# A change to a kernel

A Trainium2 kernel in raw Bass. Each change is traced through the code before it is run; then its result is given, and at the end why.

## The inputs

From the reference program:

~~~python
D_MODEL = 1024
BATCH = 1
SEQ = 256
DEPTH = 2
N_A_LAYERS = DEPTH // 2
N_B_LAYERS = DEPTH - N_A_LAYERS
D_FF = 2816
A_HEADS = 8
A_KEY_DIM = 128
A_VAL_DIM = D_MODEL // A_HEADS
A_FORGET_DIM = A_HEADS * A_KEY_DIM
A_VAL_WIDTH = A_HEADS * A_VAL_DIM
A_IN_WIDTH = 2 * A_FORGET_DIM + 2 * A_VAL_WIDTH
A_CHUNK = 64
B_WINDOWS = (128, 512, 2048)
B_DILATIONS = (1, 4, 16)
B_GROUPS = 3
B_HEADS = 16
B_HEAD_DIM = D_MODEL // B_HEADS
B_QKV_WIDTH = B_GROUPS * B_HEADS * B_HEAD_DIM
B_BLOCK = 128
NUM_BUCKETS = 32
MAX_DISTANCE = 2048
EPS = 1e-6
N_A_LAYERS_2 = DEPTH // 2
N_B_LAYERS_2 = DEPTH - N_A_LAYERS_2
HEAD_DIM = 64
SB_HEADS = D_MODEL // HEAD_DIM
SWA_Q_HEADS = D_MODEL // HEAD_DIM
SWA_KV_HEADS = 4
SWA_GROUP = SWA_Q_HEADS // SWA_KV_HEADS
WINDOW = 128
Q_BLOCK = 128
ROPE_THETA = 10000.0
RMS_EPS = 1e-6
FFN_RES_SCALE = 0.5
_drawn_inputs = setup_inputs
def setup_inputs(seed=0):
    out = dict(first_inputs(seed))
    for name, value in second_inputs(seed + 1).items():
        if name != "x":
            out[name + "_2"] = value
    return out
def setup_inputs(seed=0):
    import zlib
    import numpy as np
    out = dict(_drawn_inputs(seed))
    spreads = {}
    factors = {'k_gain': 3.381,
     'b_q_gain': 3.607,
     'ffn1_norm_2': 6.31,
     'mix_norm_2': 4.928,
     'ffn2_norm_2': 7.312,
     'kv_norm_2': 8.0,
     'swa_sinks_2': 166.074,
     'final_norm_2': 23.987}
    for name, (base, spread) in spreads.items():
        noise = np.random.default_rng([zlib.crc32(name.encode()), seed]).standard_normal(out[name].shape)
        drawn = base * np.exp(spread * noise) if base else spread * noise
        out[name] = __import__('jax').numpy.asarray(drawn.astype(out[name].dtype))
    for name, factor in factors.items():
        out[name] = (out[name] * factor).astype(out[name].dtype)
    return out
~~~

## The kernel

This version passes the check below. Parts that the changes do not touch are left out, as marked.

~~~python
from contextlib import ExitStack
import numpy as np
import concourse.bass as bass
from concourse import mybir
ALU = mybir.AluOpType
ACT = mybir.ActivationFunctionType
AX = mybir.AxisListType
F32 = mybir.dt.float32
F32R = mybir.dt.float32r
I32 = mybir.dt.int32
P = 128
T = 256
# ... lines 13 to 15 left out
FC = FF // P
# ... lines 17 to 23 left out
HEADS = 16
HD = 64
GROUPS = 3
# ... lines 27 to 30 left out
QKV = GROUPS * HEADS * HD
SWAPPED = 1
A_HEADS = 8
LEVELS = 8
KV_HEADS = 4
# ... lines 36 to 57 left out
def constants():
# ... lines 59 to 65 left out
    put("blk64", (i[:, None] // HD == i[None, :] // HD).astype(np.float32))
# ... lines 67 to 69 left out
    for t in range(P):
        if t % HD < HD // 2:
            rot[t + HD // 2, t] = -1.0
        else:
            rot[t - HD // 2, t] = 1.0
    put("rot", rot)
    for half in range(2):
        put(f"dup{half}", (i[:, None] == HD * half + i[None, :] % HD).astype(np.float32))
# ... lines 78 to 86 left out
    half = HD // 2
# ... lines 88 to 100 left out
def build_program(nc, io, upto=None):
    ctx = ExitStack()
    def sb(name, shape, dt=F32, stack=ctx):
        return stack.enter_context(nc.sbuf_tensor(name, shape, dt))
    def sem(name):
        return ctx.enter_context(nc.semaphore(name))
# ... lines 107 to 132 left out
    GAIN = {}
    rows = 0
    for name, n in (("norm_gain", 6 * KC), ("kv_norm", KC), ("ffn1_norm_2", 2 * KC), ("mix_norm_2", 2 * KC),
                    ("ffn2_norm_2", 2 * KC), ("kv_norm_2", KC), ("final_norm_2", KC)):
        GAIN[name] = rows
        rows += n
    GAIN_ROWS = rows
# ... lines 140 to 173 left out
    ROW = 3 * P
    REPEAT = P // HEADS
# ... lines 176 to 219 left out
    region = ExitStack()
# ... lines 221 to 229 left out
    kdup = sb("kdup", [P, KV_HEADS, T], F32, region)
    v2 = sb("v2", [P, 2, KV_HEADS * HD], F32, region)
# ... lines 232 to 240 left out
    ps = ctx.enter_context(nc.psum_tensor("ps", [P, 8, 2 * T], F32))
# ... lines 242 to 244 left out
    BANK_LAST = 3
# ... lines 246 to 254 left out
    evac_done = sem("evac_done")
# ... lines 256 to 311 left out
    def bank_of(fill):
        return ps[:, fill % 2, :]
    def pair(ap):
        return ap.rearrange("p (c t) -> p c t", c=2)
    def r_of(e):
        return r[:, e % 2:e % 2 + 1, :].broadcast_to([P, 2, T])
# ... lines 318 to 327 left out
    before = dict(zip(order[1:], order))
    slot0 = lambda n: (n, n // 2, n % 2, kinds[n])
    FIRST_ROWS = GAIN["kv_norm"]
    LATE_LOADS = len(GAIN) - 1 + 5
    region = ExitStack()
# ... lines 333 to 364 left out
    HG_SCORES = 3
# ... lines 366 to 380 left out
    def hg_cols(hd):
        return slice(T * (hd % 2), T * (hd % 2 + 1))
# ... lines 383 to 388 left out
    region = ExitStack()
# ... lines 390 to 392 left out
    dl_v = sb("dl_v", [P, 2, GROUPS, T // P, 4 * HD], F32, region)
# ... lines 394 to 410 left out
        sem(n) for n in ("dl_scored", "dl_biased", "dl_neg", "dl_exp", "dl_rd", "dl_sc0", "dl_sc1")]
# ... lines 412 to 417 left out
    DL_OUT = 6
# ... lines 419 to 431 left out
        return t // DL_UNIT, t % DL_UNIT, t % DL_UNIT >= 2 * GROUPS
    def dl_qk_number(t):
        u, j, _ = dl_slot(t)
        return 2 * GROUPS * u + min(j, 2 * GROUPS)
    def dl_blocks(ap, keys):
        at0 = 0 if keys == T else GROUPS * T
        return ap[:, at0:at0 + GROUPS * keys].rearrange("p (g k) -> p g k", g=GROUPS)
    dl_ps = ps[:, DL_BANK:DL_BANK + 3, :].rearrange("p b n -> p (b n)")[:, 0:3 * GROUPS * P]
    def dl_scores(keys):
        at0 = 0 if keys == T else T
        return ps[:, DL_BANK:DL_BANK + GROUPS, at0:at0 + keys]
    def dl_rows(a, g):
# ... lines 444 to 450 stand in the diff
    sk_sp = sb("sk_sp", [P, 6 * T], F32, region)
    sk_w = sb("sk_w", [P, 4, 6 * T], F32, region)
    sk_oT = [sb(f"sk_oT{n}", [P, KC, T], F32R, region) for n in range(2)]
    sk_mask = sb("sk_mask", [P, P], F32R, region)
    sk_ident = sb("sk_ident", [P, P], F32R, region)
    region.close()
# ... lines 457 to 463 stand in the diff
    SK_TICKS = SK_SLOTS + NPAIR
    SK_BANK, SK_OUT = 2, 6
    sk_all = ps[:, SK_BANK:SK_BANK + 4, :].rearrange("p b n -> p (b n)")[:, T:7 * T]
    def sk_first(ap, odd):
        return ap[:, T + 2 * T * odd:3 * T + 2 * T * odd].rearrange("p (a t) -> p a t", a=2)
    def sk_second(ap, odd):
        return ap[:, 5 * T * odd:5 * T * odd + T].rearrange("p (a t) -> p a t", a=2)
    def sk_scores_at(t):
        return [u for u in range(SK_UNITS) if t == 2 * u + 2]
    def sk_sums_at(t):
        return [u for u in range(SK_UNITS) if t == 2 * u + 4]
    def sk_values_at(t):
        return [u for u in range(SK_UNITS) if t == SK_QK + u + 1]
    kv_rope_in = sem("kv_rope_in")
    kv_rot, kv_cos, kv_sin, kv_sum, kv_dup, kv_dupd = [
        sem(n) for n in ("kv_rot", "kv_cos", "kv_sin", "kv_sum", "kv_dup", "kv_dupd")]
    KV_ROT, KV_DUP = 6, 5
    def rope_of(which):
        return rope[:, which:which + 1, :].broadcast_to([P, 2, T])
# ... lines 483 to 489 stand in the diff
    sw_max, sw_nmax, sw_sum, sw_sink, sw_den, sw_rcp = [
        sb(n, [P, 2, 2, 4], F32, region) for n in ("sw_max", "sw_nmax", "sw_sum", "sw_sink", "sw_den", "sw_rcp")]
    sw_oT = [sb(f"sw_oT{n}", [P, KC, T], F32R, region) for n in range(2)]
# ... lines 493 to 505 stand in the diff
    sw_turn = ps[:, SW_BANK:SW_BANK + 3, :].rearrange("p b n -> p (b n)")
    def sw_keys0(ap, a):
        return ap[:, T * a:T * (a + 1)]
    def sw_keys1(ap, a):
        return ap[:, 4 * T + P * a:4 * T + P * (a + 1)]
    def sw_at(t, offset):
        return [u for u in range(SW_UNITS) if u + offset == t]
    block = ctx.enter_context(nc.Block())
    @block.sync
    def _(sp):
        sp.dma_start(x_in[:, :, :], io["x"].rearrange("b (t p) d -> p (b t) d", p=P)).then_inc(x_arrived, 16)
        def load(n, n2, par, kind, source):
# ... lines 518 to 536 left out
        def twos(name, col, skip=0, count=None):
            st = {**stages[name], "base": stages[name]["base"] + 2 * skip}
            w, first = col
            take = columns(w)
            with sp.Fori(0, (count or st["count"]) // 2) as i:
                for j in range(2):
                    load(*at(st, i, j), "k8", take(2 * W2 * i + (first + W2 * j)))
# ... lines 544 to 551 left out
        def two_units(name, sources):
            st = stages[name]
            per = len(sources)
            with sp.Fori(0, HEADS // 8) as v:
                for j, (w, first) in enumerate(2 * sources):
                    load(*at(st, per * v + j // 2, j % 2), "k8", columns(w)(2 * W2 * v + (first + W2 * (j // per))))
        def units(name, sources):
            st = stages[name]
            per = len(sources)
            with sp.Fori(0, HEADS // 4) as u:
                for j, (w, first) in enumerate(sources):
                    load(*at(st, per // 2 * u + j // 2, j % 2), "k8", columns(w)(W2 * u + first))
# ... lines 564 to 588 left out
    def _(pe):
        pe.sem_inc(slot_done, 2)
        pe.sem_inc(first_half_done, 2)
        def products(n, n2, par, kind, hi, lo, fill, bank, wait_x=None, mid=None):
            pe.wait_ge(evac_done, fill + 1)
            k = 0
            total = sum(chunks for _, _, chunks in HALVES[kind])
            for half, (_, _, chunks) in enumerate(HALVES[kind]):
                pe.wait_ge(lo_done, 2 * n + half + 5)
                for k in range(k, k + chunks):
                    if wait_x:
                        pe.wait_ge(wait_x[0], wait_x[1] + k + 1)
                    for m in range(2):
                        out = ps[:, bank, T * m:T * (m + 1)]
                        w = slice(W2 * k + P * m, W2 * k + P * (m + 1))
                        nc.tensor.matmul(out, whi[:, par, w], hi[:, k, :], start=k == 0 and m == 0, stop=False)
                        nc.tensor.matmul(out, whi[:, par, w], lo[:, k, :], start=False, stop=False)
                        mm = nc.tensor.matmul(out, wlo[:, par, w], hi[:, k, :], start=False, stop=k == total - 1 and m == 1)
                k += 1
                if half == 0:
                    mm.then_inc(first_half_done, 1)
                    if mid:
                        mid()
            mm.then_inc(slot_done, 1)
        def value_products(n, n2, par, kind, hi, lo, fill, bank, mid=None):
            pe.wait_ge(evac_done, fill + 1)
            k = 0
            total = sum(chunks for _, _, chunks in HALVES[kind])
            for half, (_, _, chunks) in enumerate(HALVES[kind]):
                pe.wait_ge(lo_done, 2 * n + half + 5)
                for k in range(k, k + chunks):
                    for tt in range(T // P):
                        out, tok = ps[:, bank, W2 * tt:W2 * (tt + 1)], slice(P * tt, P * (tt + 1))
                        w = slice(W2 * k, W2 * (k + 1))
                        nc.tensor.matmul(out, hi[:, k, tok], whi[:, par, w], start=k == 0 and tt == 0, stop=False)
                        nc.tensor.matmul(out, hi[:, k, tok], wlo[:, par, w], start=False, stop=False)
                        mm = nc.tensor.matmul(out, lo[:, k, tok], whi[:, par, w], start=False, stop=k == total - 1 and tt == 1)
                k += 1
                if half == 0:
                    mm.then_inc(first_half_done, 1)
                    if mid:
                        mid()
            mm.then_inc(slot_done, 1)
        def wide_products(n, n2, par, kind, moving, fill, bank, waits, first=True, last=True, chunk0=0, mid=None):
            if first:
                pe.wait_ge(evac_done, fill + 1)
            k = 0
            total = sum(chunks for _, _, chunks in HALVES[kind])
            for half, (_, _, chunks) in enumerate(HALVES[kind]):
                pe.wait_ge(lo_done, 2 * n + half + 5)
                for k in range(k, k + chunks):
# ... lines 640 to 642 left out
                    for m in range(2):
                        out = ps[:, bank + m, :]
                        w = slice(W2 * k + P * m, W2 * k + P * (m + 1))
                        nc.tensor.matmul(out, whi[:, par, w], both, start=first and k == 0, stop=False)
                        mm = nc.tensor.matmul(out[:, 0:T], wlo[:, par, w], both[:, 0:T], start=False, stop=last and k == total - 1)
                k += 1
                if half == 0:
                    mm.then_inc(first_half_done, 1)
                    if mid:
                        mid()
            mm.then_inc(slot_done, 1)
# ... lines 654 to 657 left out
        def ffn(f):
# ... lines 659 to 668 left out
            with pe.Fori(0, NPAIR // 2) as i:
                for m in range(2):
                    for j in range(2):
# ... lines 672 to 674 left out
                        wide_products(*at(st, 2 * i + m, j), "k11", hT, st["fill"] + m + 2 * i, DOWN_BANKS[m], waits,
                                      first=j == 0, last=j == 1, chunk0=FC // 2 * j)
        def out_slot(name, m, oT, o_base, mid):
            st = stages[name]
            n, par, banks = st["base"] + m, m % 2, OUT_BANKS[name]
            def chunk(k, c):
                out, w = ps[:, banks[c // 2], T * (c % 2):T * (c % 2 + 1)], slice(D * (k % 2) + P * c, D * (k % 2) + P * (c + 1))
# ... lines 682 to 684 left out
            if m == 0:
                pe.wait_ge(evac_done, st["fill"] + 2)
            for half in range(2):
# ... lines 688 to 690 left out
                if m < NPAIR - 1:
                    for c in range(KC):
                        mm = chunk(k, c)
                    if half == 0:
                        mm.then_inc(first_half_done, 1)
                        mid()
            if m == NPAIR - 1:
                mid()
                for c in range(KC):
# ... lines 700 to 702 left out
                    mm = chunk(2 * m + 1, c)
                    if c % 2 and c < KC - 1:
                        mm.then_inc(out_ready, 1)
            mm.then_inc(slot_done, 1)
        def hgrn():
# ... lines 708 to 711 left out
            def late(t):
# ... lines 713 to 719 left out
                for hd in hg_heads(t, 4):
                    par, col = hd // 2 % 2, slice(P * (hd % 2), P * (hd % 2 + 1))
                    pe.wait_ge(hg_sm, LEVELS * (hd + 1))
                    pe.wait_ge(hg_Pcr, hd + 1)
                    pe.wait_ge(evac_done, st["fill"] + 3 * (hd // 2) + 2 + 3)
# ... lines 725 to 732 left out
                for hd in hg_heads(t, 3):
                    par, first = hd // 2 % 2, T * (hd % 2)
# ... lines 735 to 739 left out
                    for half in range(2):
                        tok = slice(P * half, P * (half + 1))
                        for level in range(LEVELS - 1):
                            at0 = P * level + P // 2 * half
                            nc.tensor.matmul(hg_all[:, at0:at0 + P // 2], hg_E[:, hd % 2, level, tok], hg_half(hg_E[:, hd % 2, level, tok], level, 1),
                                             start=True, stop=True)
                        own = slice(first + P * half, first + P * (half + 1))
# ... lines 747 to 750 left out
            for t in range(HG_TICKS):
# ... lines 752 to 762 left out
                if t == 0:
# ... lines 764 to 770 left out
                    for g in range(GROUPS):
                        mm = nc.tensor.matmul(ps[:, HG_SCORES + g, 0:ROW], rbx8[:, P * g:P * (g + 1)], onehot[:, ROW * g:ROW * (g + 1)],
                                              start=True, stop=True)
                    mm.then_inc(bias_made, 1)
                late(t)
        def dil():
            st, e, ek = stages["dil"], reads["dil"], reads["dil"] - 1
            def steps(point):
# ... lines 779 to 788 left out
                for two in dl_due(point, DL_PV):
                    u, c = divmod(two, 2)
                    pe.wait_ge(dl_PTd, 2 * two + 2)
                    pe.wait_ge(evac_done, st["fill"] + DL_UNIT * u + DL_UNIT - 1 + 3)
                    if c == 0 and u:
                        pe.wait_ge(o_ready, 8 + 2 * u)
                    for g in range(GROUPS):
                        for tile in range(2):
                            for odd in range(2):
                                v = dl_v[:, u % 2, g, tile, HD * (2 * c + odd):HD * (2 * c + odd + 1)]
                                at0, n = (T * g, T) if tile == 0 else (GROUPS * T + P * g, P)
                                mm = nc.tensor.matmul(ps[HD * odd:HD * (odd + 1), DL_OUT, T * (c + 1) - n:T * (c + 1)], v,
                                                      dl_PT[:, odd, at0:at0 + n], start=g == 0 and tile == 0 and c == 0,
                                                      stop=g == GROUPS - 1 and tile == 1, tile_position=(0, HD * odd), skip_group_check=True)
                    mm.then_inc(dl_pv, 1)
# ... lines 804 to 816 left out
                for hd in dl_due(point, DL_SCORES):
                    u, a = divmod(hd, 4)
# ... lines 819 to 823 left out
                    first = T * (a // 2)
                    for groups in ((0, SWAPPED), (2,)):
                        for tile, keys in ((1, T), (0, P)):
                            for g in groups:
                                rows = dl_rows(a, g)
                                mm = nc.tensor.matmul(dl_scores(keys)[:, g, :], dl_q[rows, g, first + P * tile:first + P * (tile + 1)],
                                                      dl_k[rows, u % 2, g, first:first + keys], start=True, stop=True,
                                                      tile_position=(rows.start, 0))
                    mm.then_inc(dl_scored, 1)
# ... lines 833 to 850 left out
        def stick():
            st, e = stages["stick"], reads["stick"]
            def early(t):
                for u in sk_sums_at(t):
                    pe.wait_ge(sk_spd, u + 1)
                    for odd in range(2):
                        nc.tensor.matmul(sk_second(sk_all, odd), const("neg_suffix"), sk_second(sk_sp, odd),
                                         start=False, stop=True, skip_group_check=True)
                        nc.tensor.matmul(sk_first(sk_all, odd), const("neg_suffix"), sk_first(sk_sp, odd),
                                         start=False, stop=False, skip_group_check=True)
                        mm = nc.tensor.matmul(sk_first(sk_all, odd)[:, :, P:T], const("neg_ones"), sk_second(sk_sp, odd),
                                              start=False, stop=True, skip_group_check=True)
                    mm.then_inc(sk_sum, 1)
            def late(t):
                for u in sk_scores_at(t):
                    pe.wait_ge(evac_done, st["fill"] + 2 * u + 1 + 3)
                    if u:
                        pe.wait_ge(sk_wr, u)
# ... lines 869 to 880 stand in the diff
                    mm.then_inc(sk_z, 1)
                for u in sk_values_at(t):
                    pe.wait_ge(sk_wr, u + 1)
                    pe.wait_ge(evac_done, st["fill"] + SK_QK + u + 3)
                    if u:
                        pe.wait_ge(o_ready, 16 + 2 * u)
                    for c in range(2):
                        for tile, weights in enumerate((sk_first, sk_second)):
                            for odd in range(2):
                                w = weights(sk_w[:, u, :], odd)[:, c, :]
                                mm = nc.tensor.matmul(ps[HD * odd:HD * (odd + 1), SK_OUT, T * c + P * tile:T * (c + 1)],
                                                      sk_v[:, u % 2, tile, HD * (2 * c + odd):HD * (2 * c + odd + 1)], w,
                                                      start=c == 0 and tile == 0, stop=tile == 1, tile_position=(0, HD * odd),
                                                      skip_group_check=True)
                    mm.then_inc(sk_pv, 1)
# ... lines 896 to 909 left out
        def swa_kv():
# ... lines 911 to 917 left out
            pe.wait_ge(evac_done, st["fill"] + 3)
# ... lines 919 to 924 left out
        def swa():
            st, e = stages["swa"], reads["swa"]
            def early(t):
                for u in sw_at(t, 1):
                    pe.wait_ge(evac_done, st["fill"] + u + 3)
# ... lines 930 to 934 left out
                for u in sw_at(t, 3):
                    pe.wait_ge(sw_sc0, u + 1)
                    pe.wait_ge(sw_sc1, u + 1)
# ... lines 938 to 943 left out
                    tr.then_inc(sw_turned, 1)
            def late(t):
                for u in sw_at(t, 3):
                    pe.wait_ge(sw_PTd, u + 1)
                    if u:
                        pe.wait_ge(o_ready, 24 + 2 * u)
                    pe.wait_ge(sw_sin, min(u + 3, SW_UNITS))
                    for c in range(2):
                        for tile, probs in enumerate((sw_keys0, sw_keys1)):
                            for odd in range(2):
                                mm = nc.tensor.matmul(ps[HD * odd:HD * (odd + 1), SW_OUT, T * c + P * tile:T * (c + 1)],
                                                      v2[:, tile, HD * u:HD * (u + 1)], probs(sw_PT, 2 * c + odd),
                                                      start=c == 0 and tile == 0, stop=tile == 1, tile_position=(0, HD * odd),
                                                      skip_group_check=True)
                    mm.then_inc(sw_pv, 1)
                for u in sw_at(t, 1):
                    pe.wait_ge(sw_qr, u + 1)
                    if u > 1:
# ... lines 962 to 972 stand in the diff
            for t in range(SW_TICKS):
                if t < SW_UNITS:
                    n = st["base"] + t
                    products(n, n // 2, n % 2, "k8", xg_hi, xg_lo, st["fill"] + t, t % 2,
                             wait_x=(xg_ready, g_before[e]) if t == 0 else None, mid=lambda: early(t))
                    if t == 0:
                        sum_squares(e)
                else:
                    out_slot("swa_out", t - SW_UNITS, sw_oT, 24, lambda: early(t))
                late(t)
        pe.wait_ge(const_in, 16)
        pe.wait_ge(rows_arrived, 16)
# ... lines 985 to 1013 left out
        for t in range(T // P):
            for c in range(2):
                mm = nc.tensor.matmul(ps[:, BANK_LAST, t:t + 1], acc[:, T * c + P * t:T * c + P * (t + 1)], ones[:, 0:1],
                                      start=c == 0, stop=c == 1)
        mm.then_inc(ss_ready, 1)
    @block.scalar
    def _(act):
        own = CONST_AT["blk64"][0]
        act.dma_start(cst[:, 0:own], io["consts"][:, 0:own]).then_inc(const_in, 16)
        rows = lambda name, n: bass.AP(io[name].tensor, 0, [[P, n], [1, P]])
        act.dma_start(rows_in[0:FIRST_ROWS, :], rows("norm_gain", FIRST_ROWS)).then_inc(rows_arrived, 16)
# ... lines 1025 to 1034 left out
        def high_x(e, m, fill):
            act.wait_ge(evac_done, fill + 3)
# ... lines 1037 to 1055 left out
        def ffn(f):
            st = stages[f"up{f}"]
            def body(i):
                p = FPAIRS * f + i
                split_high(*ahead_of(st, i, 0), (0,))
                first = isinstance(i, int) and i == 0
                act.wait_ge(slot_done, at(st, i, 0)[0] + 3)
                act.wait_ge(gr_done, p + 1)
                nc.scalar.activation(pair(gate[:, :]), wide(UP_BANKS[0], 0), ACT.Copy).then_inc(gate_copied, 1)
                split_high(*ahead_of(st, i, 0), (1,))
                if first:
# ... lines 1067 to 1076 left out
                nc.scalar.activation(pair(h[:, :]), wide(UP_BANKS[1], 0), ACT.Copy).then_inc(h_copied, 1)
                split_high(*ahead_of(st, i, 1), (1,))
                act.wait_ge(h_made, p + 1)
                nc.scalar.activation(hidden(i, 0), pair(h[:, :]), ACT.Copy).then_inc(hhi_done, 1)
# ... lines 1081 to 1092 left out
        def hgrn():
# ... lines 1094 to 1119 left out
            def store_bias(g, quarter):
                rows = REPEAT // 2
                act.dma_start(bass.AP(bias_dram.tensor, HEADS * P * ROW * g + rows * ROW * quarter, [[4 * rows * ROW, P], [ROW, rows], [1, ROW]]),
                              bias_rows[:, g:g + 1, :].broadcast_to([P, rows, ROW])).then_inc(bias_stored, 16)
            at_mask = CONST_AT["hg_mask"][0]
            act.dma_start(hg_mask[:, :, :].rearrange("p l t -> p (l t)"), io["consts"][:, at_mask:at_mask + (LEVELS - 1) * P]).then_inc(hg_mask_in, 16)
            for t in range(HG_TICKS):
# ... lines 1127 to 1132 left out
                if t < HG_SLOTS:
# ... lines 1134 to 1142 left out
                    if j != 2:
                        act.wait_ge(evac_done, st["fill"] + t + 3)
# ... lines 1145 to 1164 left out
                    if j == 1:
# ... lines 1166 to 1175 left out
                        for a in range(2):
                            cols = slice(T * a, T * (a + 1))
# ... lines 1178 to 1187 left out
        def dil():
# ... lines 1189 to 1192 left out
            def steps(point):
                slot = dl_projected(point)
                if slot is not None and not dl_slot(slot)[2]:
# ... lines 1196 to 1199 left out
                    nc.scalar.activation(dl_rr[:, :], ps[:, BANK_SUM, :], ACT.Ln, scale=1.0 / HD, bias=eps[:, :]).then_inc(dl_ln, 1)
                    act.wait_ge(dl_ln, n + 1)
                    nc.scalar.activation(dl_rr[:, :], dl_rr[:, :], ACT.Exp, scale=-0.5).then_inc(dl_rrd, 1)
                for two in dl_due(point, DL_PV):
                    u, c = divmod(two, 2)
# ... lines 1205 to 1212 left out
                for hd in dl_due(point, DL_SCORES):
                    act.wait_ge(dl_neg, hd + 1)
                    S = dl_S[:, hd % 2, :]
                    for tile, keys in ((1, T), (0, P)):
                        ex = nc.scalar.activation(dl_blocks(S, keys), dl_blocks(S, keys), ACT.Exp, bias=dl_nmax[:, hd % 2, tile:tile + 1],
# ... lines 1218 to 1221 left out
            def squared(t):
                n = dl_qk_number(t)
                act.wait_ge(evac_done, st["fill"] + t + 3)
# ... lines 1225 to 1246 left out
        def stick():
            st = stages["stick"]
            def early(t):
                for u in sk_sums_at(t):
                    act.wait_ge(sk_sum, u + 1)
                    nc.scalar.activation(sk_w[:, u, :], sk_all, ACT.Exp).then_inc(sk_wr, 1)
            def late(t):
                for u in sk_scores_at(t):
# ... lines 1255 to 1257 left out
                    nc.scalar.activation(sk_e[:, :], sk_all, ACT.Abs).then_inc(sk_abs, 1)
# ... lines 1259 to 1278 left out
        def swa_kv():
# ... lines 1280 to 1290 left out
            nc.scalar.activation(flat(kdup[:, :, :]), ps[:, KV_DUP:KV_DUP + 2, :].rearrange("p b n -> p (b n)"), ACT.Copy).then_inc(kv_dupd, 1)
        def swa():
            st = stages["swa"]
            def early(t):
                for u in sw_at(t, 3):
                    act.wait_ge(sw_turned, u + 1)
                    if u:
                        act.wait_ge(sw_pv, u)
                    nc.scalar.activation(sw_PT[:, :], sw_turn, ACT.Copy).then_inc(sw_PTd, 1)
            def late(t):
                for u in sw_at(t, 3):
                    act.wait_ge(sw_pv, u + 1)
                    nc.scalar.activation(flat(sw_oT[0][:, 2 * u:2 * u + 2, :]), ps[:, SW_OUT, :], ACT.Copy).then_inc(sw_ohi, 1)
# ... lines 1304 to 1332 left out
        for name in GAIN:
            if name != "norm_gain":
                n = int(np.prod(io[name].shape)) // P
                first = GAIN[name] - FIRST_ROWS
                act.dma_start(rows_late[first:first + n, :], rows(name, n)).then_inc(late_arrived, 16)
        act.dma_start(aux_in[0:2 * A_HEADS, :], rows("a_lb_logits", 2 * A_HEADS)).then_inc(late_arrived, 16)
        act.dma_start(aux_in[2 * A_HEADS:2 * A_HEADS + 1, :], io["a_out_gain"]).then_inc(late_arrived, 16)
        for n, name in enumerate(("k_gain", "b_q_gain")):
            src = bass.AP(io[name].tensor, 0, [[HD, GROUPS], [0, 2], [1, HD]])
            first = 2 * A_HEADS + 1 + GROUPS * n
            act.dma_start(aux_in[first:first + GROUPS, :].rearrange("g (a d) -> g a d", a=2), src).then_inc(late_arrived, 16)
# ... lines 1344 to 1366 left out
    def _(dve):
        dve.sem_inc(lo_done, 4)
        dve.sem_inc(evac_done, 2)
# ... lines 1370 to 1377 left out
        def update_x(e, m, source, scale):
            if e == 0:
                op = nc.vector.tensor_copy(xpair(m), source)
            else:
                op = nc.vector.scalar_tensor_tensor(xpair(m), source, scale, xpair(m), ALU.mult, ALU.add)
            op.then_inc(evac_done, 1)
# ... lines 1384 to 1392 left out
        def norm(e, between=None, cols=T, bank=BANK_SUM):
            dve.wait_ge(ss_ready, e + 1)
            nc.vector.tensor_scalar(ms[:, 0:cols], ps[:, bank, 0:cols], 1.0 / D, EPS, ALU.mult, ALU.add).then_inc(ms_ready, 1)
# ... lines 1396 to 1402 left out
            nc.vector.scalar_tensor_tensor(r[:, e % 2, 0:cols], newton[:, 1, 0:cols], 1.5, r0[:, 0:cols], ALU.add, ALU.mult).then_inc(r_ready, 1)
# ... lines 1404 to 1409 left out
        def scaled(out, fill, e, factor=None):
            if factor is None:
                op = nc.vector.tensor_tensor(pair(out), pair(bank_of(fill)), r_of(e), ALU.mult)
            else:
                op = nc.vector.scalar_tensor_tensor(pair(out), pair(bank_of(fill)), factor, r_of(e), ALU.mult, ALU.mult)
            op.then_inc(evac_done, 1)
# ... lines 1416 to 1423 left out
        def scaled_values(out, fill):
            for tt in range(T // P):
                op = nc.vector.tensor_scalar(out[:, tt, :], bank_of(fill)[:, W2 * tt:W2 * (tt + 1)], r_col[:, tt:tt + 1], None, ALU.mult)
            op.then_inc(evac_done, 1)
        def ffn(f):
            st, e = stages[f"up{f}"], reads[f"up{f}"]
            def body(i):
                p = FPAIRS * f + i
                first = isinstance(i, int) and i == 0
                split_low(*ahead_of(st, i, 0), (0,))
                dve.wait_ge(gate_copied, p + 1)
                nc.vector.tensor_tensor(pair(gate[:, :]), wide(UP_BANKS[0], 1), pair(gate[:, :]), ALU.add).then_inc(evac_done, 1)
                if first:
                    split_low(*ahead_of(st, i, 0), (1,))
                    stage_norm(f"up{f}")
                dve.wait_ge(evac_done, st["fill"] + 2 * i + 3)
                nc.vector.tensor_tensor(pair(gate[:, :]), pair(gate[:, :]), r_of(e), ALU.mult).then_inc(gate_made, 1)
                if not first:
                    split_low(*ahead_of(st, i, 0), (1,))
                dve.wait_ge(gate_exp, p + 1)
                nc.vector.tensor_scalar(gate_e[:, :], gate_e[:, :], EXP_MAX, 1.0, ALU.min, ALU.add).then_inc(gate_den, 1)
                split_low(*ahead_of(st, i, 1), (0,))
                dve.wait_ge(h_copied, p + 1)
                nc.vector.tensor_tensor(pair(h[:, :]), wide(UP_BANKS[1], 1), pair(h[:, :]), ALU.add).then_inc(evac_done, 1)
                dve.wait_ge(gs_done, p + 1)
                dve.wait_ge(evac_done, st["fill"] + 2 * i + 4)
# ... lines 1450 to 1453 left out
            for m in range(NPAIR):
                split_low(*ahead_of(st, m, 0))
                dve.wait_ge(slot_done, at(st, m, 1)[0] + 3)
                nc.vector.scalar_tensor_tensor(pair(xpair(m)), wide(DOWN_BANKS[m % 2], 1), 0.5, pair(xpair(m)), ALU.mult, ALU.add).then_inc(half_added, 1)
                dve.wait_ge(half_added, NPAIR * f + m + 1)
                nc.vector.scalar_tensor_tensor(pair(xpair(m)), wide(DOWN_BANKS[m % 2], 0), 0.5, pair(xpair(m)), ALU.mult, ALU.add).then_inc(evac_done, 1)
# ... lines 1460 to 1475 left out
        def hgrn():
            st, e = stages["hgrn"], reads["hgrn"]
            def sigmoid_one(n, tile):
                dve.wait_ge(hg_e, n)
                nc.vector.tensor_scalar(tile, tile, EXP_MAX, 1.0, ALU.min, ALU.add).then_inc(hg_d, 1)
# ... lines 1481 to 1529 left out
            for t in range(HG_TICKS):
                if t < HG_SLOTS:
                    u, j = hg_slot(t)
                    n = st["base"] + t
                    if t == 1:
                        dve.wait_ge(lb_exp, 1)
                        nc.vector.tensor_tensor(lbt[:, 2, :], lbt[:, 0, :], lbt[:, 1, :], ALU.add).then_inc(lb_ready, 1)
# ... lines 1537 to 1545 left out
                    if j == 2:
                        dve.wait_ge(hg_s, 3 * u + 2)
                        for a in range(2):
                            hd, cols = 2 * u + a, slice(T * a, T * (a + 1))
                            nc.vector.tensor_scalar(hg_exp[1][:, cols], hg_exp[1][:, cols], oml[:, hd:hd + 1], lb[:, hd:hd + 1],
                                                    ALU.mult, ALU.add).then_inc(hg_f, 1)
                    if t % 3 == 0 and 0 < t <= HG_QFI:
# ... lines 1553 to 1556 left out
                        for a in range(2):
                            cols = slice(T * a, T * (a + 1))
                            nc.vector.tensor_tensor_scan(hg_c[:, cols], ones[:, 0:1].broadcast_to([P, T]),
                                                         hg_exp[1][:, cols], 0.0, ALU.mult, ALU.add).then_inc(hg_cum, 1)
                        for a in range(2):
                            hd, cols = 2 * v + a, slice(T * a, T * (a + 1))
                            dve.wait_ge(hg_l, 3 * v + 3)
                            dve.wait_ge(hg_cum, hd + 1)
                            nc.vector.scalar_tensor_tensor(hg_ck[:, cols], hg_exp[2][:, cols], ln_oml[:, hd:hd + 1], hg_c[:, cols],
                                                           ALU.subtract, ALU.add).then_inc(hg_ckd, 1)
# ... lines 1567 to 1577 left out
                    else:
                        scaled(hg_raw[(0, 1, None, u % 2)[j]][:, :], st["fill"] + t, e)
# ... lines 1580 to 1605 left out
        def dil():
            st, e, ek = stages["dil"], reads["dil"], reads["dil"] - 1
            def steps(point):
# ... lines 1609 to 1624 left out
                for two in dl_due(point, DL_PV):
                    u, c = divmod(two, 2)
# ... lines 1627 to 1636 left out
                for hd in dl_due(point, DL_SCORES):
# ... lines 1638 to 1642 left out
                    for tile, keys in ((1, T), (0, P)):
                        nc.vector.tensor_tensor_reduce(dl_blocks(S, keys), dl_scores(keys), dl_bias[:, hd % 2, :, T - keys:T],
                                                       1.0, -3.0e38, ALU.add, ALU.max, dl_max[:, hd % 2, tile:tile + 1]).then_inc(dl_biased, 1)
                    dve.wait_ge(dl_biased, 2 * hd + 2)
                    nc.vector.tensor_scalar(dl_nmax[:, hd % 2, :], dl_max[:, hd % 2, :], -1.0, None, ALU.mult).then_inc(dl_neg, 1)
            nc.vector.tensor_scalar(q_gain[:, :], aux[:, HG_NORM + 1 + GROUPS:HG_NORM + 1 + 2 * GROUPS], HD ** -0.5, None, ALU.mult).then_inc(q_gain_ready, 1)
# ... lines 1649 to 1651 left out
            for t in range(DL_TICKS):
                steps(2 * t)
                if t < DL_SLOTS:
# ... lines 1655 to 1661 left out
                    else:
# ... lines 1663 to 1665 left out
                        scaled(dl_t[:, t % 2, :], st["fill"] + t, ek if j % 2 else e)
# ... lines 1667 to 1676 left out
                steps(2 * t + 1)
        def stick():
            st, e = stages["stick"], reads["stick"]
            def late(t):
                for u in sk_scores_at(t):
                    dve.wait_ge(sk_ln, u + 1)
                    if u:
                        dve.wait_ge(sk_sum, u)
                    nc.vector.scalar_tensor_tensor(sk_sp[:, :], sk_all, 0.0, sk_e[:, :], ALU.max, ALU.add).then_inc(sk_spd, 1)
                for u in sk_values_at(t):
                    dve.wait_ge(sk_ohi, u + 1)
                    nc.vector.tensor_tensor(flat(sk_oT[1][:, 2 * u:2 * u + 2, :]), ps[:, SK_OUT, :],
# ... lines 1689 to 1695 stand in the diff
                    out_slot("stick_out", t - SK_SLOTS)
                    late(t)
                    continue
                dve.wait_ge(slot_done, n + 3)
                if t < SK_QK:
                    u = t // 2
# ... lines 1702 to 1712 stand in the diff
                    u = t - SK_QK
                    if u > 1:
                        dve.wait_ge(sk_pv, u - 1)
                    scaled_values(sk_v[:, u % 2, :, :], st["fill"] + t)
                split_low(n + 2, (n + 2) // 2, n % 2, kinds[n + 2], (0, 1) if t else (1,))
                late(t)
        def swa_kv():
            st, e = stages["swa_kv"], reads["swa_kv"]
            stage_norm("swa_kv", lambda: split_low(*ahead_of(st, 0, 0), (0,)))
            norm_columns(3, e)
            for j in range(2):
                dve.wait_ge(slot_done, st["base"] + j + 3)
                if j == 0:
                    scaled(kv_t[:, :], st["fill"], e)
# ... lines 1727 to 1732 left out
            nc.vector.tensor_tensor(pair(kv_s[:, :]), pair(ps[:, KV_ROT, :]), rope_of(1), ALU.mult).then_inc(kv_sin, 1)
            dve.wait_ge(kv_cos, 1)
            dve.wait_ge(kv_sin, 1)
            nc.vector.tensor_tensor(kv_c[:, :], kv_c[:, :], kv_s[:, :], ALU.add).then_inc(kv_sum, 1)
            split_low(*ahead_of(st, 0, 1))
        def swa():
            st, e = stages["swa"], reads["swa"]
            def early(t):
                for u in sw_at(t, 1):
                    dve.wait_ge(sw_rot, u + 1)
                    if u:
                        dve.wait_ge(sw_qr, u)
                    nc.vector.tensor_tensor(pair(sw_s[:, :]), pair(ps[:, SW_OUT, :]), rope_of(1), ALU.mult).then_inc(sw_sin, 1)
                    dve.wait_ge(sw_cos, u + 1)
# ... lines 1747 to 1756 stand in the diff
                    nc.vector.tensor_tensor(flat(sw_oT[1][:, 2 * u:2 * u + 2, :]), ps[:, SW_OUT, :],
                                            flat(sw_oT[0][:, 2 * u:2 * u + 2, :]).bitcast(F32), ALU.subtract).then_inc(o_ready, 2)
                for u in sw_at(t, 1):
                    dve.wait_ge(sw_scored, u + 1)
                    if u > 1:
                        dve.wait_ge(sw_turned, u - 1)
                    for a in range(4):
                        for tile in range(2):
                            keys = T if tile else P
                            nc.vector.tensor_tensor_reduce(sw_biased(u, a, tile), sw_scores(a, tile), swa_mask[:, T - keys:T], 1.0,
                                                           sinks[:, 4 * u + a:4 * u + a + 1], ALU.add, ALU.max,
                                                           sw_max[:, u % 2, tile, a:a + 1]).then_inc(sw_masked, 1)
                    dve.wait_ge(sw_masked, 8 * u + 8)
                    nc.vector.tensor_scalar(sw_nmax[:, u % 2, :, :], sw_max[:, u % 2, :, :], -1.0, None, ALU.mult).then_inc(sw_neg, 1)
                    dve.wait_ge(sw_neg, u + 1)
                    nc.vector.tensor_tensor(sw_sink[:, u % 2, :, :], sw_nmax[:, u % 2, :, :],
                                            sinks[:, 4 * u:4 * u + 4].unsqueeze(1).broadcast_to([P, 2, 4]), ALU.add).then_inc(sw_dm, 1)
            def last(t):
                for u in sw_at(t, 2):
                    dve.wait_ge(sw_snk, u + 1)
                    dve.wait_ge(sw_exp, 8 * u + 8)
                    nc.vector.tensor_tensor(sw_den[:, u % 2, :, :], sw_sum[:, u % 2, :, :], sw_sink[:, u % 2, :, :], ALU.add).then_inc(sw_dn, 1)
                    dve.wait_ge(sw_dn, u + 1)
                    nc.vector.reciprocal(sw_rcp[:, u % 2, :, :], sw_den[:, u % 2, :, :]).then_inc(sw_rd, 1)
                    dve.wait_ge(sw_rd, u + 1)
# ... lines 1782 to 1788 stand in the diff
                if t < SW_UNITS:
                    dve.wait_ge(slot_done, st["base"] + t + 3)
                    if t > 1:
                        dve.wait_ge(sw_rot, t - 1)
                        dve.wait_ge(sw_cos, t - 1)
                    scaled(sw_t[:, t % 2, :], st["fill"] + t, e, HD ** -0.5)
                    split_low(*ahead_of(st, t // 2, t % 2), (0, 1) if t else (1,))
                elif t < SW_UNITS + 2:
                    out_slot("swa_out", t - SW_UNITS)
                late(t)
                if t >= SW_UNITS + 2:
                    out_slot("swa_out", t - SW_UNITS)
# ... lines 1801 to 1836 left out
    def _(pool):
        pool.sem_inc(gr_done, 1)
        pool.sem_inc(hT_ready, 1)
        def add_squares(e, m):
            pool.wait_ge(acc_done, NPAIR * e + m)
            pool.wait_ge(sq_done, (NPAIR - 1) * e + m)
            nc.gpsimd.tensor_tensor(acc[:, :], acc[:, :], squares_of[m][:, :], ALU.add).then_inc(acc_done, 1)
        def ffn(f):
            st, e = stages[f"up{f}"], reads[f"up{f}"]
            pool.wait_ge(r_ready, e + 1)
            with pool.Fori(0, FPAIRS) as i:
                p = FPAIRS * f + i
                pool.wait_ge(gate_made, p + 1)
                nc.gpsimd.tensor_tensor(pair(gate_r[:, :]), pair(gate[:, :]), r_of(e), ALU.mult).then_inc(gr_done, 1)
# ... lines 1851 to 1854 left out
                nc.gpsimd.tensor_tensor(hidden(i, 1), pair(h[:, :]), hidden(i, 0).bitcast(F32), ALU.subtract).then_inc(hT_ready, 1)
# ... lines 1856 to 1860 left out
        def hgrn():
            nc.gpsimd.memset(hg_P[:, :, :], 0.0).then_inc(hg_zero, 1)
            for t in range(HG_TICKS):
# ... lines 1864 to 1880 left out
                for hd in hg_heads(t, 0):
# ... lines 1882 to 1885 left out
                    for level in range(LEVELS):
                        b = 1 << level
                        first, second = hg_half(c, level, 0), hg_half(c, level, 1)
                        middle = first[:, :, b - 1:b].broadcast_to([P, T // (2 * b), b])
# ... lines 1890 to 1892 left out
                for u in hg_units(t, 0):
                    pool.wait_ge(hg_on, 2 * u + 2)
                    pool.wait_ge(hg_gs, u + 1)
                    out = flat(hg_out[:, 2 * u:2 * u + 2, :])
                    nc.gpsimd.tensor_tensor(out, out, hg_g[:, :], ALU.mult).then_inc(hg_og, 1)
            out_stage("hgrn_out")
        def dil():
            st = stages["dil"]
            for point in range(2 * DL_TICKS):
                for hd in dl_due(point, DL_SCALE):
                    pool.wait_ge(dl_rd, hd + 1)
                    own = dl_S[:, hd % 2, GROUPS * T:]
# ... lines 1905 to 1911 stand in the diff
            pool.wait_ge(evac_done, st["fill"] + 3)
            pool.wait_ge(kv_rope_in, 32)
# ... lines 1914 to 1920 stand in the diff
                    if u > 1:
                        pool.wait_ge(sw_qr, u - 1)
                    nc.gpsimd.tensor_tensor(pair(sw_c[:, u % 2, :]), pair(sw_t[:, u % 2, :]), rope_of(0), ALU.mult).then_inc(sw_cos, 1)
                if u:
                    pool.wait_ge(sw_rd, u)
                    own = sw_S[:, (u - 1) % 2, 4 * T:6 * T].rearrange("p (a k) -> p a k", a=4)
                    nc.gpsimd.tensor_tensor(own, own, sw_rcp[:, (u - 1) % 2, 0, :].unsqueeze(2).broadcast_to([P, 4, P]), ALU.mult).then_inc(sw_sc0, 1)
            out_stage("swa_out")
        for m in range(1, NPAIR):
            add_squares(0, m)
        for layer in layers:
            if layer.startswith("ffn"):
# ... lines 1933 to 1950 left out
def swapped_heads(w):
    w = np.array(w)
    at0 = SWAPPED * HEADS * HD
    group = w[..., at0:at0 + HEADS * HD]
    w[..., at0:at0 + HEADS * HD] = group.reshape(*group.shape[:-1], HEADS // 2, 2, HD)[..., ::-1, :].reshape(group.shape)
    return w
def kernel(**inputs):
# ... lines 1958 to 1964 left out
    io = {name: nc.dram_tensor(f"in_{name}", a.shape, F32, kind="ExternalInput").ap() for name, a in arrays.items()}
    io["out"] = nc.dram_tensor("out", (1, T, D), F32, kind="ExternalOutput").ap()
# ... lines 1967 to 1969 left out
~~~

## The check

Each version is built for the chip and then run in the instruction-level simulator with its race detector on. The run must end, and the outputs must be finite and agree with the reference within bounds. A version can fail by a data race, a semaphore race, a deadlock, NaN or inf, wrong values, a read of memory that it has not written, or a refusal by the build. The simulator fills memory that was never written with NaN and refuses most reads of bytes that still belong to an earlier tile.

## Change 1, to the kernel above

~~~diff
--- before.py
+++ after.py
@@ -444,7 +444,7 @@
         odd = (a + (g == SWAPPED)) % 2
         return slice(HD * odd, HD * (odd + 1))
     region = ExitStack()
-    sk_q = sb("sk_q", [P, 2, 2, 2 * T], F32, region)
+    sk_q = sb("sk_q", [P, 2, 2 * T], F32, region)
     sk_k = sb("sk_k", [P, 2, 2 * T], F32, region)
     sk_v = sb("sk_v", [P, 2, T // P, 4 * HD], F32, region)
     sk_e = sb("sk_e", [P, 6 * T], F32, region)
@@ -457,7 +457,6 @@
     sk_const = sem("sk_const")
     sk_z, sk_abs, sk_ex, sk_ln, sk_spd, sk_sum, sk_wr = [sem(n) for n in ("sk_z", "sk_abs", "sk_ex", "sk_ln", "sk_spd", "sk_sum", "sk_wr")]
     sk_pv, sk_ohi = [sem(n) for n in ("sk_pv", "sk_ohi")]
-    sk_zero = sem("sk_zero")
     SK_UNITS = HEADS // 4
     SK_QK = 2 * SK_UNITS
     SK_SLOTS = SK_QK + SK_UNITS
@@ -483,7 +482,7 @@
     region = ExitStack()
     sw_t = sb("sw_t", [P, 2, 2 * T], F32, region)
     sw_c = sb("sw_c", [P, 2, 2 * T], F32, region)
-    sw_q = sb("sw_q", [P, 2, 2, 2 * T], F32, region)
+    sw_q = sb("sw_q", [P, 2, 2 * T], F32, region)
     sw_s = sb("sw_s", [P, 2 * T], F32, region)
     sw_S = sb("sw_S", [P, 2, 6 * T], F32, region)
     sw_PT = sb("sw_PT", [P, 6 * T], F32, region)
@@ -493,13 +492,15 @@
     region.close()
     sw_rot, sw_cos, sw_sin, sw_qr, sw_scored, sw_masked, sw_neg, sw_dm, sw_exp, sw_snk = [
         sem(n) for n in ("sw_rot", "sw_cos", "sw_sin", "sw_qr", "sw_scored", "sw_masked", "sw_neg", "sw_dm", "sw_exp", "sw_snk")]
-    sw_dn, sw_rd, sw_sc0, sw_sc1, sw_turned, sw_PTd, sw_pv, sw_ohi, sw_zero = [
-        sem(n) for n in ("sw_dn", "sw_rd", "sw_sc0", "sw_sc1", "sw_turned", "sw_PTd", "sw_pv", "sw_ohi", "sw_zero")]
+    sw_dn, sw_rd, sw_sc0, sw_sc1, sw_turned, sw_PTd, sw_pv, sw_ohi = [
+        sem(n) for n in ("sw_dn", "sw_rd", "sw_sc0", "sw_sc1", "sw_turned", "sw_PTd", "sw_pv", "sw_ohi")]
     SW_UNITS = HEADS // 4
     SW_TICKS = SW_UNITS + NPAIR
     SW_BANK, SW_OUT = 3, 7
+    SW_FIRST = (5, 6)
     def sw_scores(a, tile):
-        return ps[:, SW_BANK + a // 2, T * (a % 2):T * (a % 2 + 1)] if tile else ps[:, SW_BANK + 2, P * a:P * (a + 1)]
+        c, odd = divmod(a, 2)
+        return ps[:, SW_BANK + odd, T * c:T * (c + 1)] if tile else ps[:, SW_FIRST[odd], P * c:P * (c + 1)]
     def sw_biased(u, a, tile):
         S = sw_S[:, u % 2, :]
         return S[:, T * a:T * (a + 1)] if tile else S[:, 4 * T + P * a:4 * T + P * (a + 1)]
@@ -869,12 +870,12 @@
                     mask = sk_mask[:, :].unsqueeze(1).broadcast_to([P, 2, P])
                     pe.wait_ge(sk_const, 2)
                     for c in range(2):
-                        for odd in range(2):
-                            q, first = sk_q[:, u % 2, odd, T * c:T * (c + 1)], T * c
-                            nc.tensor.matmul(sk_first(sk_all, odd)[:, c, :], sk_k[:, u % 2, first:first + P], q,
-                                             start=c == 0, stop=False, skip_group_check=True)
-                            nc.tensor.matmul(sk_second(sk_all, odd)[:, c, :], sk_k[:, u % 2, first + P:first + T], q[:, P:T],
-                                             start=c == 0, stop=False, skip_group_check=True)
+                        for scores, at0 in ((sk_first, 0), (sk_second, P)):
+                            for odd in range(2):
+                                rows, first = slice(HD * odd, HD * (odd + 1)), T * c + at0
+                                nc.tensor.matmul(scores(sk_all, odd)[:, c, :], sk_k[rows, u % 2, first:first + P],
+                                                 sk_q[rows, u % 2, first:T * (c + 1)], start=c == 0, stop=False,
+                                                 tile_position=(rows.start, 0), skip_group_check=True)
                     for odd in range(2):
                         for out in (sk_first(sk_all, odd)[:, :, 0:P], sk_second(sk_all, odd)):
                             mm = nc.tensor.matmul(out, sk_ident[:, :], mask, start=False, stop=True, skip_group_check=True)
@@ -962,11 +963,12 @@
                         pe.wait_ge(sw_PTd, u - 1)
                     if u:
                         pe.wait_ge(sw_masked, 8 * u)
-                    for a in range(4):
+                    for c in range(2):
                         for tile, keys in ((1, T), (0, P)):
-                            first = T * (a // 2) + P * tile
-                            mm = nc.tensor.matmul(sw_scores(a, tile), sw_q[:, u % 2, a % 2, first:first + P], kdup[:, u, 0:keys],
-                                                  start=True, stop=True)
+                            for odd in range(2):
+                                rows, first = slice(HD * odd, HD * (odd + 1)), T * c + P * tile
+                                mm = nc.tensor.matmul(sw_scores(2 * c + odd, tile), sw_q[rows, u % 2, first:first + P], kdup[rows, u, 0:keys],
+                                                      start=True, stop=True, tile_position=(rows.start, 0))
                     mm.then_inc(sw_scored, 1)
             pe.wait_ge(kv_dupd, 1)
             pe.wait_ge(evac_done, stages["swa_kv"]["fill"] + 1 + 3)
@@ -1689,7 +1691,6 @@
                                             flat(sk_oT[0][:, 2 * u:2 * u + 2, :]).bitcast(F32), ALU.subtract).then_inc(o_ready, 2)
             stage_norm("stick", lambda: split_low(*ahead_of(st, 0, 0), (0,)))
             norm_columns(2, e)
-            dve.wait_ge(sk_zero, 1)
             for t in range(SK_TICKS):
                 n = st["base"] + t
                 if t >= SK_SLOTS:
@@ -1702,11 +1703,7 @@
                     if u > 1:
                         dve.wait_ge(sk_z, u - 1)
                     if t % 2 == 0:
-                        for odd in range(2):
-                            rows = slice(HD * odd, HD * (odd + 1))
-                            op = nc.vector.scalar_tensor_tensor(pair(sk_q[rows, u % 2, odd, :]), pair(bank_of(st["fill"] + t)[rows, :]), HD ** -0.5,
-                                                                r_of(e)[rows, :, :], ALU.mult, ALU.mult)
-                        op.then_inc(evac_done, 1)
+                        scaled(sk_q[:, u % 2, :], st["fill"] + t, e, HD ** -0.5)
                     else:
                         scaled(sk_k[:, u % 2, :], st["fill"] + t, e)
                 else:
@@ -1747,10 +1744,7 @@
                     dve.wait_ge(sw_sin, u + 1)
                     if u > 1:
                         dve.wait_ge(sw_scored, u - 1)
-                    for odd in range(2):
-                        rows = slice(HD * odd, HD * (odd + 1))
-                        op = nc.vector.tensor_tensor(sw_q[rows, u % 2, odd, :], sw_c[rows, u % 2, :], sw_s[rows, :], ALU.add)
-                    op.then_inc(sw_qr, 1)
+                    nc.vector.tensor_tensor(sw_q[:, u % 2, :], sw_c[:, u % 2, :], sw_s[:, :], ALU.add).then_inc(sw_qr, 1)
             def late(t):
                 for u in sw_at(t, 3):
                     dve.wait_ge(sw_ohi, u + 1)
@@ -1782,7 +1776,6 @@
                     own = sw_S[:, u % 2, 0:4 * T].rearrange("p (a k) -> p a k", a=4)
                     nc.vector.tensor_tensor(own, own, sw_rcp[:, u % 2, 1, :].unsqueeze(2).broadcast_to([P, 4, T]), ALU.mult).then_inc(sw_sc1, 1)
             stage_norm("swa", lambda: split_low(*ahead_of(st, 0, 0), (0,)))
-            dve.wait_ge(sw_zero, 1)
             for t in range(SW_TICKS):
                 early(t)
                 last(t)
@@ -1905,7 +1898,6 @@
                     nc.gpsimd.tensor_tensor(own, own, dl_rcp[:, hd % 2, 0:1].broadcast_to([P, GROUPS * P]), ALU.mult).then_inc(dl_sc0, 1)
             out_stage("dil_out")
         def stick():
-            nc.gpsimd.memset(sk_q[:, :, :, :], 0.0).then_inc(sk_zero, 1)
             out_stage("stick_out")
         def swa_kv():
             st = stages["swa_kv"]
@@ -1914,7 +1906,6 @@
             nc.gpsimd.tensor_tensor(pair(kv_c[:, :]), pair(kv_t[:, :]), rope_of(0), ALU.mult).then_inc(kv_cos, 1)
         def swa():
             st = stages["swa"]
-            nc.gpsimd.memset(sw_q[:, :, :, :], 0.0).then_inc(sw_zero, 1)
             for u in range(SW_UNITS + 1):
                 if u < SW_UNITS:
                     pool.wait_ge(evac_done, st["fill"] + u + 3)
~~~

### Trace

1. The hunks in order.
 - `sk_q` goes from `[P, 2, 2, 2 * T]` to `[P, 2, 2 * T]`, so the later `sk_` buffers move 4096 bytes down.
 - The semaphore `sk_zero` goes.
 - `sw_q` shrinks likewise.
 - `sw_zero` goes. `SW_FIRST = (5, 6)` is new. `sw_scores` now puts 256-key scores in bank 3 + odd and 128-key scores in bank 5 or 6.
 - The stick scores become row-tiled matmuls with K=64 and `tile_position=(rows.start, 0)`.
 - The swa scores become row-tiled in the same manner, looping c, tile, odd.
 - The wait on `sk_zero` goes. The `sk_q` write becomes one `scaled(...)`. The `sw_q` write becomes one add. The wait on `sw_zero` goes.
 - Both Pool memsets go.

2. Stick arithmetic. Are the zeros of the old `sk_q` still needed? Before, each query copy held one head's 64 rows and zeros elsewhere, contracted over 128 rows. Now the contraction covers only rows 0-63 or 64-127 of `sk_k` and `sk_q`, which gives the same sum.
 - c=1, at0=0: keys 256:384, queries 256:512, output 256 columns.
 - c=1, at0=P: first=384, keys 384:512, queries 384:512, output 128 columns.
 - Both shapes match `sk_first` and `sk_second`. `scaled` writes all 128 rows before `evac_done`, so no byte is left NaN.

3. Stick banks. Can two row tiles meet in one bank? `sk_all` starts at column T of bank 2. `sk_first` odd 0 is flat 2T:4T, bank 3; odd 1 is bank 4. `sk_second` odd 0 is the upper half of bank 2; odd 1 is the lower half of bank 5. Row tile 0 therefore owns banks 3 and 2, and row tile 64 owns 4 and 5. The Trainium skill's PSUM page says that different row tiles may not write one bank at once; here they never share one. `start=c == 0` clears each bank once, and c=1 lands on clear bits in disjoint columns. The mask matmuls that follow are full-height and accumulate as before. This closes.

4. Removed `sk_zero`. Did it carry an order for the reused bytes? At t=0 the DVE writes `sk_q` only after `stage_norm("stick")`, whose `norm` waits `ss_ready`. That follows the x updates of `down4`, hence the PE's use of the old buffers. The reuse guard `dve.wait_ge(sk_z, u - 1)` for u>1 stays. The writers of `sk_mask` and `sk_ident` stand in left-out lines. Nothing printed turns this into a fault.

5. The `sw_q` write. `sw_c[:, u % 2, :]` and `sw_s` are added after the waits on `sw_cos` and `sw_sin`, with `sw_scored` u-1 guarding reuse. All 128 rows are written before `sw_qr`. The scores contract `sw_q[rows, ...]` with `kdup[rows, u, 0:keys]`; old `sw_q` zeros selected those same rows. Values agree.

6. Swa row tiles. For odd 0 the banks are 3 and 5, for odd 1 they are 4 and 6. Row tiles do not share a bank, and c selects columns T*c or P*c. Each product is a single matmul with start and stop, so cleared neighbours inside these banks are harmless to each other. Bank 6, however, is new to this loop; the old scores stopped at `SW_BANK + 2`, bank 5.

7. Who else owns bank 6 in swa? With `SW_UNITS` = 4, projections use banks 0 and 1 at ticks 0 to 3, and `out_slot("swa_out", t - 4, ...)` begins at tick 4. Its output uses `banks[c // 2]` with KC = 8, each bank holding two T-wide chunks: four full banks, written by every m and kept accumulating to m=3. `OUT_BANKS` is left out, but the ticks decide it.
 - Transposes `sw_turn` fill banks 3, 4 and 5 at ticks 3 to 6 (u = t - 3).
 - Values and rotation use `SW_OUT` = bank 7 through tick 6.
 - `out_slot` runs m=0, 1, 2 at ticks 4, 5, 6.
 The passing kernel can keep its four accumulators only in the remaining banks 0, 1, 2 and 6. So bank 6 holds output sums.

8. Tick by tick on the PE.
 - Tick 3: `late(3)` scores u=2 into bank 6.
 - Tick 4: `out_slot` m=0 writes all eight chunks, two of them in bank 6. Then `late(4)` scores u=3 with `start=True` into bank 6, columns 0:128 and 128:256.
 The second order destroys m=0's partial sums in columns 0:256, and the start flag clears the bits of the entire bank. At m=1, columns 256:512 overwrite rather than add. By the skill's PSUM page this gives wrong numbers and no error.

9. Is there also an unordered read? The DVE reads `sw_scores(3, 0)` and `sw_scores(1, 0)` from bank 6 in its `late(3)` for u=2, raising `sw_masked` to 24. Does anything hold the PE's m=0 until then?
 - The printed wait is `pe.wait_ge(evac_done, st["fill"] + 2)`; the u=3 projection's evacuation is done by the DVE before `late(3)` reaches the masks.
 - The readiness of the unit-0 output is `o_ready`, raised in the first loop of `late(3)`, ahead of the mask loop.
 - The next printed PE wait on `sw_masked` is `8 * u` = 24, in `late(4)`, after `out_slot` m=0. For m=0, the `mid` call runs `early(4)`, which waits on rotation and unit-1 scaling, and comes only after half 0's chunks are issued.
 So PE writes to bank 6 and the DVE's reads of u=2 scores lie side by side with no printed order. The lines 682-690 are left out; weight and output waits belong there, and `sw_masked` had no reason to.

10. The same pair recurs at tick 5: the DVE masks u=3 (needs `sw_scored` 4) after raising `o_ready` for unit 1, while the PE goes on to m=1 in bank 6. Its weights were split two slots earlier, so `lo_done` does not hold it either. The hazard is thus met twice, both times in one bank and in the same quadrants.

11. Removed `sw_zero`: `stage_norm("swa")` still waits `ss_ready`, and `sw_c` is guarded by `evac_done`. Space only shrinks. These close.

12. Forecast: bank 6 is shared by the new odd 128-key scores and the output sums. The unordered PE write against the DVE read comes at tick 4, before any output can be compared; the lost partial sums would follow. The race ranks first.

Verdict before the run: it fails with a data race (chance of passing: 5 in 100).

### Result

The version failed with a data race.

~~~text
PsumBankConflict: PSUM bank conflict (core 0): PE WRITE(ps) and the earlier DVE READ(ps) both use PSUM bank 6, partitions 0-31, and nothing orders them: the earlier instruction is DVE instruction #1741 and engine PE is only synchronized with DVE instructions through #1728.
Prior Instruction I-16459 : DVE TENSOR_TENSOR_REDUCE_ADD_MAX out=[dt.float32@sw_S_set+1408:[[3072, 128], [1, 128]], dt.float32@sw_max_set+3:[[16, 128], [1, 1]]] in=[dt.float32@ps_set+3200:[[4096, 128], [1, 128]], dt.float32@swa_mask_set+128:[[256, 128], [1, 128]], dt.float32@sinks_set+11:[[16, 128], [1, 1]], 1] isa_opcode=174 verify=True op_name=TENSOR_TENSOR_REDUCE_ADD_MAX rd1_en=True subdim=0 shape=CustomDveShape.TTSS imm2=0.0 row=2 perf_max=0 stateful=False 
Current Instruction I-10276 :  PE Matmult out=[dt.float32@ps_set+3072:[[4096, 128], [1, 256]]] in=[dt.float32r@sw_oT0_set:[[2048, 128], [1, 256]], dt.float32r@whi_set+768:[[5632, 128], [1, 128]]] start_tensor_calc=True stop_tensor_calc=False tile_size=(128, 128) tile_position=(0, 0) 
~~~

## Trying a fix

Step 9 found this: `SW_FIRST` gives odd 128-key scores bank 6; DVE #1741 reads offset 3200 there while PE, synchronized through #1728, writes `swa_out` sums at 3072. The scores must leave bank 6; bank 5 holds all four, provided a semaphore separates its two row tiles.

~~~diff
--- before.py
+++ after.py
@@ -498,8 +498,8 @@
     SW_TICKS = SW_UNITS + NPAIR
     SW_BANK, SW_OUT = 3, 7
-    SW_FIRST = (5, 6)
+    sw_even = sem("sw_even")
     def sw_scores(a, tile):
         c, odd = divmod(a, 2)
-        return ps[:, SW_BANK + odd, T * c:T * (c + 1)] if tile else ps[:, SW_FIRST[odd], P * c:P * (c + 1)]
+        return ps[:, SW_BANK + odd, T * c:T * (c + 1)] if tile else ps[:, SW_BANK + 2, P * a:P * (a + 1)]
     def sw_biased(u, a, tile):
         S = sw_S[:, u % 2, :]
@@ -964,10 +964,14 @@
                     if u:
                         pe.wait_ge(sw_masked, 8 * u)
-                    for c in range(2):
-                        for tile, keys in ((1, T), (0, P)):
-                            for odd in range(2):
+                    for tile, keys, odds in ((0, P, (0,)), (1, T, (0, 1)), (0, P, (1,))):
+                        if odds == (1,):
+                            pe.wait_ge(sw_even, u + 1)
+                        for c in range(2):
+                            for odd in odds:
                                 rows, first = slice(HD * odd, HD * (odd + 1)), T * c + P * tile
                                 mm = nc.tensor.matmul(sw_scores(2 * c + odd, tile), sw_q[rows, u % 2, first:first + P], kdup[rows, u, 0:keys],
                                                       start=True, stop=True, tile_position=(rows.start, 0))
+                        if odds == (0,):
+                            mm.then_inc(sw_even, 1)
                     mm.then_inc(sw_scored, 1)
             pe.wait_ge(kv_dupd, 1)
~~~

The scores again occupy banks 3 to 5, exactly 1536 columns, so `swa_out` keeps bank 6 alone and its partial sums survive. `sw_even` rises once per unit after both row-0 products in bank 5, and the row-64 products wait for `u + 1`. Every product starts and stops by itself, so start flags lose no data. One semaphore is added after two were removed. The remaining risk lies in errors hidden behind the first stop, in the later ticks. Chance of passing: 88 in 100.

The patched version passed the check.

The run confirms that the race is gone and the outputs agree; the patched version was not run on a chip. The patch cures the fault: the scores leave bank 6, and `sw_even` orders the two row tiles in bank 5. It gives up the overlap of even and odd 128-key products, keeping it for the 256-key ones. No run tested `sw_even` alone. The stick scores need no such wait, since their row tiles have separate banks.

## Why change 1 failed

Two engines that use one PSUM bank and quadrant must be ordered. The rule comes from the message and the Trainium skill's PSUM page, which reports `PSUM_COLLISION` and wrong data, so on a chip the results can be wrong if the accesses overlap; besides, the tick-4 scores start over live output sums. Before the change all scores lay in banks 3 to 5, apart from those sums.

The trace in hindsight. The forecast was right, and by the right cause. Steps 7 to 9 decided it: bank 6 holds output sums, and the wait on `sw_masked` 24 comes only after half 0's chunks of m=0 are issued.

Step 7 inferred the output banks with `OUT_BANKS` left out; the message confirms bank 6. Step 9 rested on the left-out output waits; the message settles that none orders the pair. Step 9 also counts lines 682-690 as left out, but lines 685 to 687 are printed and hold the `evac_done` wait that it quotes; its conclusion stands. Step 10's repeat at tick 5 and step 8's lost sums were not reached by a run. The patched version keeps the scores out of bank 6, so it has neither.

To carry over. When an output is moved to another PSUM bank, list every other user of that bank during the same ticks, and check both that no write or start flag there destroys live sums and that the accesses of any two engines to one quadrant of that bank are ordered.
